# A change to a kernel

A Trainium2 kernel in Tile. Each change is traced through the code before it is run; then its result is given, and at the end why.

## The inputs

From the reference program:

~~~python
D_MODEL = 1024
BATCH = 1
SEQ = 512
DEPTH = 1
CTX_LEN = 256
GRID_W = 64
CHUNK = 64
N_DIR = 2
GLA_HEADS = 4
GLA_DK = 64
GLA_DV = 128
GLA_RANK = 16
GLA_TAU = 16.0
GLA_QK = GLA_HEADS * GLA_DK
GLA_V = GLA_HEADS * GLA_DV
GDN_HEADS = 4
GDN_DK = 128
GDN_DV = 128
GDN_QK = GDN_HEADS * GDN_DK
GDN_V = GDN_HEADS * GDN_DV
CONV_K = 3
CONV_CH = 2 * GDN_QK + GDN_V
EPS = 1e-6
SPLIT_SIZES = (GLA_QK, GLA_QK, GLA_V, GLA_V, N_DIR * GLA_RANK,
               GDN_QK, GDN_QK, GDN_V, GDN_V, N_DIR * GDN_HEADS, N_DIR * GDN_HEADS,
               2 * D_MODEL)
D_IN = sum(SPLIT_SIZES)
DEPTH_2 = 2
HEAD_DIM = 64
NSA_HEADS = 4
NSA_KV_HEADS = 1
CMP_LEN = 32
CMP_STRIDE = 16
CMP_HIDDEN = 128
SEL_BLOCK = 64
SEL_TOP = 16
NSA_WINDOW = 512
MLA_HEADS = 4
MLA_Q_RANK = 256
MLA_KV_RANK = 128
MLA_NOPE = 64
MLA_ROPE = 32
MLA_V = 64
ROPE_THETA = 10000.0
SWA_HEADS = 8
SWA_KV_HEADS = 1
SWA_WINDOW = 128
REL_BUCKETS = 32
REL_MAX_DIST = 512
N_BIAS_HEADS = NSA_HEADS + SWA_HEADS
NEG = -1e30
def setup_inputs(seed=0):
    out = dict(first_inputs(seed))
    for name, value in second_inputs(seed + 1).items():
        if name != "x":
            out[name + "_2"] = value
    return out
def setup_inputs(seed=0):
    import zlib
    import numpy as np
    out = dict(_drawn_inputs(seed))
    spreads = {}
    factors = {'c_ctx': 2.693,
     'gla_ub': 5.999,
     'gla_onorm': 4.464,
     'gdn_onorm': 4.427,
     'b_gate': 4.251,
     'mla_q_norm_2': 3.016,
     'swa_sinks_2': 6.147}
    for name, (base, spread) in spreads.items():
        noise = np.random.default_rng([zlib.crc32(name.encode()), seed]).standard_normal(out[name].shape)
        drawn = base * np.exp(spread * noise) if base else spread * noise
        out[name] = __import__('jax').numpy.asarray(drawn.astype(out[name].dtype))
    for name, factor in factors.items():
        out[name] = (out[name] * factor).astype(out[name].dtype)
    return out
~~~

## The kernel

This version passes the check below. Parts that the changes do not touch are left out, as marked.

~~~python
import math
from contextlib import ExitStack
from itertools import zip_longest
import numpy as np
import concourse.bass as bass
import concourse.tile as tile
from concourse import mybir
F32 = mybir.dt.float32
F32R = mybir.dt.float32r
I32 = mybir.dt.int32
AF = mybir.ActivationFunctionType
ALU = mybir.AluOpType
AX = mybir.AxisListType
PSUM = bass.MemoryType.PSUM
DRAM = bass.MemoryType.DRAM
P = 128
D = 1024
KT = D // P
T = 512
TC = 256
TA = T + TC
NT = T // P
NTC = TC // P
EPS = 1e-6
NEG = -1e30
# ... lines 26 to 39 left out
def const_tables_gla():
    c = {}
    s, t = np.arange(P)[:, None], np.arange(P)[None, :]
    c["diag2"] = 2.0 * np.eye(P)
    for m in (64, 32, 16, 8, 4, 2, 1):
        c[f"gl{m}"] = (s // (2 * m) == t // (2 * m)) & (s // m != t // m)
    return {k: np.ascontiguousarray(v, np.float32) for k, v in c.items()}
def const_tables_tri():
    c = {}
    s, t = np.arange(P)[:, None], np.arange(P)[None, :]
    same = s // 64 == t // 64
    c["tri_f"] = same & (s <= t)
    c["tri_b"] = same & (s >= t)
    c["tri_a"] = same
    return {k: np.ascontiguousarray(v, np.float32) for k, v in c.items()}
def t5_bucket(d):
    d = np.maximum(d, 0)
    large = 16 + (np.log(np.maximum(d, 1).astype(np.float32) / np.float32(16))
                  / np.float32(math.log(512 / 16)) * np.float32(16)).astype(np.int32)
    return np.where(d < 16, d, np.minimum(large, 31))
# ... lines 60 to 82 left out
def packed(tables):
    at, n = {}, 0
    for name, v in tables.items():
        at[name] = (n, v.shape[1])
        n += v.shape[1]
    return at, n
TABLES = (const_tables(), *const_tables_2(), const_tables_gla(), const_tables_tri())
BANKS = {"mm": "A", "sm": "EBB", "cm0": "AC", "cm1": "A", "tr": "D", "f": "B", "b": "C", "o": "D", "g": "E",
         "st": "BBCCDE", "s": "B", "ot": "C", "oo": "DE", "nv": "A", "nk": "A", "nc": "B", "nq": "A", "ng": "A", "lq": "A", "lk": "A", "gb": "AABBCCDE", "sq": "A", "mp": "AABC", "gp": "A", "lx": "AE", "ly": "B", "gt": "B", "fa": "A", "fb": "A", "fc": "A", "mt": "D", "ga": "A", "ro": "AABBCCDE"}
class K:
    def __init__(self, tc, ins, ctx, dbg=None):
        self.tc, self.nc, self.ins, self.ctx = tc, tc.nc, ins, ctx
        self.dbg = dbg or (lambda *a: None)
        self.n = 0
        self.flip = 0
        self.tables = {}
        self.turn = {}
    def pool(self, name, bufs=1, space=None, stack=None, side=None):
        kw = {} if space is None else {"space": space}
        if side:
            kw["side"] = side
        return (stack or self.ctx).enter_context(self.tc.tile_pool(name=name, bufs=bufs, **kw))
    def t(self, pool, shape, dt=F32, tag=None, bufs=None):
        self.n += 1
        kw = {} if bufs is None else {"bufs": bufs}
        return pool.tile(list(shape), dt, tag=tag or f"t{self.n}", name=f"{tag or 't'}_{self.n}", **kw)
    def one(self, stack, shape, dt=F32, side=None):
        self.n += 1
        return self.t(self.pool(f"p{self.n}", stack=stack, side=side), shape, dt)
    def ps(self, name="sm"):
        self.turn[name] = self.turn.get(name, -1) + 1
        tags = BANKS[name]
        tag = tags[self.turn[name] % len(tags)]
        return self.t(self.psum, [P, 512], F32, tag=tag, bufs=1 + (tag in "ABC"))
    def load_tables(self, which, stack=None, side=None, rows=P, t=None):
        at, n = packed(TABLES[which])
        if t is None:
            t = self.t(self.pool(f"tables{which}", stack=stack, side=side), [P, n], F32)
        self.nc.sync.dma_start(t[:rows], self.ins[f"const{which}"][:rows])
        self.tables.update({name: t[:, a:a + m] for name, (a, m) in at.items()})
    def const(self, name):
        return self.tables[name]
def mm(k, out, lhsT, rhs, start=True, stop=True, **kw):
    return k.nc.tensor.matmul(out, lhsT, rhs, start=start, stop=stop, **kw)
def tr(k, out, in_):
    return k.nc.tensor.transpose(out, in_, k.ident[:in_.shape[0], :in_.shape[0]])
def flat(ap):
    names = " ".join(f"d{i}" for i in range(len(ap.shape)))
    return ap.rearrange(f"{names} -> ({names})") if len(ap.shape) > 1 else ap
def bc(ap, shape):
    return ap.to_broadcast(shape)
def split(k, raw, hi, lo):
    k.nc.scalar.copy(hi, raw)
    k.flip += 1
    eng = k.nc.gpsimd if k.flip % 2 else k.nc.vector
    eng.tensor_tensor(lo, raw, hi.bitcast(F32), op=ALU.subtract)
class Weights:
    def __init__(self, k, src, pieces, kt=KT, width=P):
# ... lines 141 to 148 left out
        for k0 in range(0, kt, self.per):
            n = min(self.per, kt - k0)
            raw, hi, lo = (k.t(k.wpool, [P, n, width], dt, tag=tag, bufs=k.w_bufs)
                           for tag, dt in (("wraw", F32), ("whi", F32R), ("wlo", F32R)))
            for g0, g1 in gaps:
                k.nc.gpsimd.memset(raw[:, :, g0:g1], 0.0)
            for col, m, at in pieces:
                k.nc.sync.dma_start(raw[:, :, at:at + m], w[:, k0:k0 + n, col:col + m])
            split(k, raw, hi, lo)
            self.tiles.append((hi, lo))
    def __call__(self, kt, c0, n):
        return [x[:, kt % self.per, c0:c0 + n] for x in self.tiles[kt // self.per]]
def three(k, out, a, b, first, last):
    (ahi, alo), (bhi, blo) = a, b
    mm(k, out, ahi, bhi, start=first, stop=False)
    mm(k, out, ahi, blo, start=False, stop=False)
    mm(k, out, alo, bhi, start=False, stop=last)
def project(k, w, h, n=T, c0=0, tag="mm", step=T):
    ps = k.ps(tag)
    m = h[0].shape[1]
    for a in range(0, n, step):
        b = min(a + step, n)
        for kt in range(m):
            three(k, ps[:, a:b], w(kt, c0, P), [x[:, kt, a:b] for x in h], kt == 0, kt == m - 1)
    return ps[:, :n]
def by_tokens(k, w, h, tt, n, ps=None, kts=range(KT)):
    ps = k.ps("mm") if ps is None else ps
    for kt in kts:
        three(k, ps[:, :n], [x[:, kt, tt * P:tt * P + P] for x in h], w(kt, 0, n), kt == 0, kt == KT - 1)
    return ps[:, :n]
def power(k, out, x, scale, eps):
    nc = k.nc
    nc.vector.tensor_scalar(out, x, scale, eps, op0=ALU.mult, op1=ALU.add)
    nc.gpsimd.tensor_tensor(out, out, k.mhalf[:out.shape[0], :out.shape[1]], op=ALU.pow)
def rms_rows(k, pool, x, n, tag):
    nc = k.nc
    junk = k.t(pool, [P, n], F32, tag="junk", bufs=2)
    ss = k.t(pool, [P, 1], F32, tag=tag + "ss", bufs=4)
    nc.scalar.activation(junk, x, AF.Square, accum_out=ss)
    r = k.t(pool, [P, 1], F32, tag=tag + "r", bufs=4)
    power(k, r, ss, 1.0 / n, EPS)
    return r
def setup(k):
    nc = k.nc
    k.cpool = k.pool("consts")
    k.dram = k.pool("dram", space=DRAM)
    k.psum = k.pool("psum", space=PSUM)
    k.wpool = k.pool("w")
    k.w_bufs = 4
    k.ident = k.t(k.cpool, [P, P], F32)
    k.mhalf = k.t(k.cpool, [P, 32], F32)
    nc.vector.memset(k.mhalf, -0.5)
    k.ones = k.t(k.cpool, [P, P], F32)
    nc.vector.memset(k.ones, 1.0)
def load_vectors(k, stack):
    nc, ins, pool = k.nc, k.ins, k.cpool
    first = [("c", "c", 8), ("c_ctx", "c_ctx", 8)]
    rows = [("b_mod", "b_mod", 24), ("norm_g", "norm_g", 8),
            ("b_gate", "b_gate", 16), ("gla_ub", "gla_ub", 4),
            ("q_norm", "mla_q_norm_2", 4), ("kv_norm", "mla_kv_norm_2", 2),
            ("gla_onorm", "gla_onorm", 1), ("gdn_onorm", "gdn_onorm", 1)]
    k.vec = {}
    tmp = k.pool("vec", stack=stack, side="right")
# ... lines 212 to 220 left out
        ps = k.ps("st")
# ... lines 222 to 232 left out
def modulate(k, hx, hc, lhs, tab, tri, room):
    nc, ins = k.nc, k.ins
    V, A, G = nc.vector, nc.scalar, nc.gpsimd
# ... lines 236 to 256 left out
        for kt in range(KT):
# ... lines 258 to 276 left out
        ps = k.ps("st")
# ... lines 278 to 287 left out
        for v, src, (hi, lo) in ((1, cT, hc), (0, xT, hx)):
# ... lines 289 to 293 left out
def silu2(k, out, x, tmp=None):
    tmp = out if tmp is None else tmp
    k.nc.scalar.activation(tmp, x, AF.Tanh, scale=0.5)
    k.nc.vector.scalar_tensor_tensor(out, tmp, 1.0, x, op0=ALU.add, op1=ALU.mult)
def first_block(k, es):
    spill = {n: k.t(k.dram, [m, P, T], F32) for n, m in (("ma", 8), ("bg", 4), ("mb", 8))}
    spill["gt"] = k.t(k.dram, [2, 512], F32)
    win = k.ins["w_in"][0]
    with ExitStack() as e0:
        rq = k.t(k.cpool, [P, NT, 4], F32)
        op = k.pool("o", stack=e0, side="right")
        with ExitStack() as e1:
            hx = [k.one(e1, [P, KT, T], F32R) for _ in range(2)]
            big = k.pool("fb", stack=e1)
            tab = k.t(big, [P, packed(TABLES[0])[1]])
            s = {"kn": k.t(big, [P, 6, 4, P], F32), "v": k.t(big, [P, 6, 4, P], F32),
                 "kc": k.t(big, [P, 4, TC], F32), "kq": k.t(big, [P, 4, 8, P], F32), "rq": rq}
            oa = k.t(op, [P, NT, 4, P], F32, tag="o", bufs=1)
            with ExitStack() as e2:
                hc = [k.one(e2, [P, KT, TC], F32R) for _ in range(2)]
                tri = k.one(e2, [P, 3 * P])
                lhs = k.t(big, [P, KT, 2], F32)
                modulate(k, hx, hc, lhs, tab, tri, [s[n] for n in ("kn", "v", "kq")])
                with ExitStack() as e3:
                    bias_rows(k, e3)
                k.dbg("hx_hi", hx[0].bitcast(F32))
                k.dbg("hx_lo", hx[1].bitcast(F32))
                cp = k.pool("conv", stack=e2)
                with ExitStack() as e3:
                    k.load_tables(3, e3, side="right")
                    lp = k.pool("gla", stack=e3, side="right")
                    gates = small_block(k, big, lp, win, hx, hc)
                    gla(k, lp, win, hx, hc, gates, oa, 0)
                    convs(k, cp, win, hx, hc, 0, s)
                    gla(k, lp, win, hx, hc, gates, oa, 1)
                    k.dbg("oa", oa)
                convs(k, cp, win, hx, hc, 1, s)
            gp = k.pool("gdnp", stack=e1, side="right")
            gc = k.pool("gdnc", stack=e1, side="right")
            fp = k.pool("fill", stack=e1)
            ya = [k.one(e1, [P, 4, T], F32R) for _ in range(2)]
            gla_out(k, fp, win, hx, oa, ya)
            ob = k.t(op, [P, NT, 4, P], F32, tag="o", bufs=1)
            units = [gdn_prepare(k, gp, gc, gates, pp, s) for pp in range(2)]
            for pp in [0, 1, 0, 1, 0, 1]:
                ready = next(units[pp])
                if ready:
                    units[pp] = ready
            gdn_chains(k, gp, gc, gates, s, units, ob)
            fillers(k, fp, win, hx, lhs, ya, spill)
            k.dbg("rq", rq)
            k.dbg("ob", ob)
        x = k.t(k.pool("x", stack=es), [P, NT, D], F32)
        k.lpool = k.pool("layer", stack=es)
        k.nc.sync.dma_start(x, k.ins["x"][0].rearrange("(t p) d -> p t d", p=P))
        merge(k, ob, rq, spill, x)
    return x
def residual_gate(k, pool, lhs, spill):
    nc = k.nc
    ps = k.ps("mm")
    for kt in range(KT):
        for j in range(2):
            w = k.t(k.wpool, [P, 512], F32, tag="wraw", bufs=k.w_bufs)
            nc.sync.dma_start(w, k.ins["w_mod"][0, kt * P:(kt + 1) * P, 2 * D + 512 * j:2 * D + 512 * j + 512])
            mm(k, ps[32 * j:32 * j + 2], lhs[:, kt], w, kt == 0, kt == KT - 1)
    y = k.t(pool, [P, T], F32, tag="fill", bufs=2)
    for j in range(2):
        nc.vector.tensor_copy(y[32 * j:32 * j + 1], ps[32 * j:32 * j + 1])
        nc.sync.dma_start(spill["gt"][j:j + 1], y[32 * j:32 * j + 1])
def fillers(k, pool, win, hx, lhs, ya, spill):
    nc = k.nc
    for b in range(4):
        y = k.t(pool, [P, T], F32, tag="fill", bufs=2)
        silu2(k, y, project(k, Weights(k, win, [(3104 + P * b, P, 0)]), hx, T, tag='fa', step=256))
        nc.sync.dma_start(spill["bg"][b], y)
    for b in range(16):
        if b == 12:
            residual_gate(k, pool, lhs, spill)
        y = k.t(pool, [P, T], F32, tag="fill", bufs=2)
        ps = project(k, Weights(k, win, [(3632 + P * b, P, 0)]), hx, T, tag='fb', step=256)
        nc.scalar.activation(y, ps, AF.Tanh, bias=k.bgate2[:, b:b + 1], scale=0.5)
        if b < 8:
            if b % 2 == 0:
                w = Weights(k, k.ins["w_gla_out"][0], [(P * b, 256, 0)], kt=4, width=256)
            ps = project(k, w, ya, T, b % 2 * P, tag='fc', step=256)
            nc.vector.scalar_tensor_tensor(y, y, 1.0, ps, op0=ALU.add, op1=ALU.mult)
            nc.sync.dma_start(spill["ma"][b], y)
        else:
            nc.sync.dma_start(spill["mb"][b - 8], y)
def rows_out(k, mT, src, done):
    for c in range(0, D, 256):
        w = Weights(k, src, [(c, 256, 0)], width=256)
        ps = [k.ps("ro")[:, :256] for _ in range(NT)]
        for kt in (range(8),):
            for tt in range(NT):
                by_tokens(k, w, mT, tt, 256, ps[tt], kt)
        for tt in range(NT):
            done(tt, c, ps[tt])
def merge(k, ob, rq, spill, x):
    nc, ins = k.nc, k.ins
    V, A, G = nc.vector, nc.scalar, nc.gpsimd
    with ExitStack() as es:
        yb = [k.one(es, [P, 4, T], F32R) for _ in range(2)]
        mT = [k.one(es, [P, KT, T], F32R) for _ in range(2)]
        gt, bm, fg = (k.one(es, [P, D]) for _ in range(3))
        pool = k.pool("merge", stack=es)
        for pp in range(2):
            heads = slice(2 * pp, 2 * pp + 2)
            ss = k.t(pool, [P, NT, 2], F32, tag="oss", bufs=2)
            r2 = k.t(pool, [P, NT, 2], F32, tag="or2", bufs=2)
            rf = rq[:, :, heads]
            for i in range(8):
                junk = k.t(pool, [P, P], F32, tag="bjunk", bufs=2)
                A.activation(junk, ob[:, i // 2, 2 * pp + i % 2], AF.Square, accum_out=ss[:, i // 2, i % 2:i % 2 + 1])
            V.tensor_tensor(r2, rf, rf, op=ALU.mult)
            V.tensor_tensor(ss, ss, r2, op=ALU.mult)
            power(k, ss.rearrange("p t h -> p (t h)"), ss.rearrange("p t h -> p (t h)"), 1.0 / P, EPS)
            V.tensor_tensor(ss, ss, rf, op=ALU.mult)
            V.tensor_tensor(ob[:, :, heads], ob[:, :, heads], bc(ss[:, :, :, None], [P, NT, 2, P]), op=ALU.mult)
            for h in (2 * pp, 2 * pp + 1):
                y = k.t(pool, [P, T], F32, tag="y", bufs=3)
                nc.sync.dma_start(y, spill["bg"][h])
                ps = k.ps("mt")
                for i in range(NT):
                    tr(k, ps[:, i * P:(i + 1) * P], ob[:, i, h])
                y4, p4 = (a.rearrange("p (i u j) -> p i u j", u=2, j=64) for a in (y, ps))
                for u in range(2):
                    V.scalar_tensor_tensor(y4[:, :, u], p4[:, :, 1 - u], k.vec["gdn_onorm"][:, 0:1], y4[:, :, u],
                                           op0=ALU.mult, op1=ALU.mult)
                split(k, y, yb[0][:, h], yb[1][:, h])
        nc.sync.dma_start(gt, flat(spill["gt"]).partition_broadcast(P))
        nc.sync.dma_start(bm, ins["b_mod"][0, 2 * D:].partition_broadcast(P))
        nc.sync.dma_start(fg, ins["final_g"].partition_broadcast(P))
        V.tensor_tensor(gt, gt, bm, op=ALU.add)
        V.tensor_scalar(gt, gt, 0.25, None, op0=ALU.mult)
        for b2 in range(4):
            w = Weights(k, ins["w_gdn_out"][0], [(256 * b2, 256, 0)], kt=4, width=256)
            for u in range(2):
                b = 2 * b2 + u
                g, m = (k.t(pool, [P, T], F32, tag=tag, bufs=3) for tag in "gm")
                nc.sync.dma_start(g, spill["mb"][b])
                nc.sync.dma_start(m, spill["ma"][b])
                ps = project(k, w, yb, T, u * P, tag='mp')
                V.scalar_tensor_tensor(g, g, 1.0, ps, op0=ALU.add, op1=ALU.mult)
                G.tensor_tensor(m, m, g, op=ALU.add)
                split(k, m, mT[0][:, b], mT[1][:, b])
        sq = k.t(pool, [P, NT, 4], F32)
        def done(tt, c, ps):
            t = k.t(pool, [P, 256], F32, tag="rt", bufs=2)
            V.tensor_tensor(t, ps, gt[:, c:c + 256], op=ALU.mult)
            xs = x[:, tt, c:c + 256]
            (V if c == D - 256 else G).tensor_tensor(xs, xs, t, op=ALU.add)
            A.activation(t, xs, AF.Square, accum_out=sq[:, tt, c // 256:c // 256 + 1])
            if c == D - 256:
                r = k.t(pool, [P, 1], F32, tag="mr", bufs=4)
                V.tensor_reduce(r, sq[:, tt], op=ALU.add, axis=AX.X)
                power(k, r, r, 1.0 / D, EPS)
                V.scalar_tensor_tensor(x[:, tt], x[:, tt], r, fg, op0=ALU.mult, op1=ALU.mult)
        rows_out(k, mT, ins["w_o"][0], done)
def gla_out(k, pool, win, hx, oa, ya):
    nc = k.nc
    V, A, G = nc.vector, nc.scalar, nc.gpsimd
    junk = k.t(pool, [P, T], F32, tag="fill", bufs=2)[:, :P]
    ss = k.t(pool, [P, 16], F32)
    for i in range(16):
        A.activation(junk, oa[:, i // 4, i % 4], AF.Square, accum_out=ss[:, i:i + 1])
    power(k, ss, ss, 1.0 / P, EPS)
    for i in range(NT):
        V.tensor_tensor(oa[:, i], oa[:, i], bc(ss[:, 4 * i:4 * i + 4, None], [P, 4, P]), op=ALU.mult)
    for h in range(4):
        y = k.t(pool, [P, T], F32, tag="fill", bufs=2)
        silu2(k, y, project(k, Weights(k, win, [(1024 + P * h, P, 0)]), hx, T, tag='gp', step=256))
        ps = k.ps("gt")
# ... lines 467 to 470 left out
def softplus_tail(k, u, e):
    nc = k.nc
    for a, b in zip(u, e):
        nc.vector.scalar_tensor_tensor(b, a, -1.0, a, op0=ALU.mult, op1=ALU.max)
    for b in e:
        nc.scalar.activation(b, b, AF.Exp, scale=-1.0)
    for b in e:
        nc.scalar.activation(b, b, AF.Ln, bias=1.0)
def small_block(k, pool, lpool, win, hx, hc):
    nc, ins = k.nc, k.ins
    V, A, G = nc.vector, nc.scalar, nc.gpsimd
# ... lines 482 to 497 left out
    ps = k.ps()
# ... lines 499 to 503 left out
    V.tensor_scalar(beta, beta, 0.5, 0.5, op0=ALU.mult, op1=ALU.add)
# ... lines 505 to 509 left out
    V.scalar_tensor_tensor(u, u, 0.0, e, op0=ALU.max, op1=ALU.add)
# ... lines 511 to 515 left out
    ps = k.ps()
# ... lines 517 to 529 left out
    V.tensor_tensor(ekl, tot, gam, op=ALU.subtract)
    V.tensor_scalar(ekl, ekl, 0.0, None, op0=ALU.min)
# ... lines 532 to 547 left out
        ps = k.ps()
# ... lines 549 to 555 left out
def gla(k, pool, win, hx, hc, g, oa, b):
    nc, ins = k.nc, k.ins
    V, A, G = nc.vector, nc.scalar, nc.gpsimd
# ... lines 559 to 569 left out
        V.scalar_tensor_tensor(gg[d], gg[d], 0.0, cum[d], op0=ALU.min, op1=ALU.subtract)
# ... lines 571 to 574 left out
    G.tensor_tensor(cum[1], cum[1], gg[1], op=ALU.subtract)
# ... lines 576 to 584 left out
    A.activation(qT, project(k, w, hx, T, tag='ga'), AF.Copy, scale=0.125)
# ... lines 586 to 600 left out
        G.tensor_tensor(e, e, kT, op=ALU.mult)
# ... lines 602 to 683 left out
        ps = k.ps()
# ... lines 685 to 689 left out
def conv_block(k, pool, win, hx, hc, blk, y, out, bank):
    nc = k.nc
    V, A, G = nc.vector, nc.scalar, nc.gpsimd
# ... lines 693 to 712 left out
    ps = project(k, w, hx, T, tag=bank, step=256).rearrange("p (r c) -> p r c", c=64)
    A.copy(pad[:, 1:9, 1:65], ps)
    def tap(j):
        return pad[:, j // 3:j // 3 + 8, j % 3:j % 3 + 64], k.conv[:, j, blk:blk + 1]
    acc = y[:, -T:].rearrange("p (r c) -> p r c", c=64)
    part = k.t(pool, [P, T], F32, tag="th", bufs=1).rearrange("p (r c) -> p r c", c=64)
    A.activation(acc, ps, AF.Copy, scale=tap(4)[1])
# ... lines 720 to 732 left out
        V.scalar_tensor_tensor(acc, src, c, acc, op0=ALU.mult, op1=ALU.add)
    V.tensor_tensor(acc, acc, part, op=ALU.add)
# ... lines 735 to 738 left out
def by_tile(ap):
    return ap.rearrange("p (t a) (b j) -> p t (a b) j", a=2, b=2)
def convs(k, pool, win, hx, hc, pp, s):
    nc = k.nc
    V, A, G = nc.vector, nc.scalar, nc.gpsimd
    kn, v, kc, kq, rq = (s[n] for n in ("kn", "v", "kc", "kq", "rq"))
    for hd in (2 * pp, 2 * pp + 1):
        y = k.t(pool, [P, TA], F32, tag="y", bufs=2)
        conv_block(k, pool, win, hx, hc, 4 + hd, y, None, f"cm{pp}")
        rk = k.t(pool, [P, 6], F32, tag="rk", bufs=2)
        for a, n in ((0, 2), (2, 4)):
            ps = k.ps("tr")
            for t in range(n):
                tr(k, ps[:, t * P:(t + 1) * P], y[:, (a + t) * P:(a + t + 1) * P])
            for t in range(n):
                junk = k.t(pool, [P, P], F32, tag="sq", bufs=1)
                A.activation(junk, ps[:, t * P:(t + 1) * P], AF.Square, accum_out=rk[:, a + t:a + t + 1])
            power(k, rk[:, a:a + n], rk[:, a:a + n], 1.0, 4 * EPS)
            V.tensor_tensor(kn[:, a:a + n, hd], ps[:, :n * P].rearrange("p (t d) -> p t d", d=P),
                            bc(rk[:, a:a + n, None], [P, n, P]), op=ALU.mult)
            ps = k.ps("tr")
            for t in range(n):
                tr(k, ps[:, t * P:(t + 1) * P], kn[:, a + t, hd])
            if a:
                A.copy(by_tile(kq[:, hd])[:, :, 0:4:3],
                       ps.rearrange("p (t u j) -> p t u j", u=2, j=64))
            else:
                A.copy(kc[:, hd], ps[:, :n * P])
    for hd in (2 * pp, 2 * pp + 1):
        y = k.t(pool, [P, TA], F32, tag="y", bufs=2)
        conv_block(k, pool, win, hx, hc, 8 + hd, y, None, f"cm{pp}")
        for a, n in ((0, 2), (2, 4)):
            ps = k.ps("tr")
            for t in range(n):
                tr(k, ps[:, t * P:(t + 1) * P], y[:, (a + t) * P:(a + t + 1) * P])
            A.activation(v[:, a:a + n, hd], ps[:, :n * P].rearrange("p (t d) -> p t d", d=P), AF.Copy, scale=0.5)
    for hd in (2 * pp, 2 * pp + 1):
        y = k.t(pool, [P, TA], F32, tag="y", bufs=2)
        q = by_tile(kq[:, hd])[:, :, 1:3].rearrange("p t u j -> p t (u j)")
        conv_block(k, pool, win, hx, None, hd, y[:, :T], q, f"cm{pp}")
        ps = k.ps("tr")
        for t in range(NT):
            sq = k.t(pool, [P, P], F32, tag="sq", bufs=1)
            A.activation(sq, q[:, t], AF.Square)
            mm(k, ps[:, t:t + 1], sq, k.ones[:, 0:1])
        r = k.t(pool, [P, NT], F32, tag="rqh", bufs=2)
        power(k, r, ps[:, :NT], 1.0, 4 * EPS)
        for u in range(2):
            G.tensor_scalar(rq[64 - 64 * u:128 - 64 * u, :, hd], r[64 * u:64 * u + 64], 128.0 ** -0.5, 0.0,
                            op0=ALU.mult, op1=ALU.add)
def gdn_prepare(k, pool, late, g, pp, s):
    nc = k.nc
    V, A, G = nc.vector, nc.scalar, nc.gpsimd
    kc, kq = s["kc"], s["kq"]
    tags = ('g', 'f', 'b') if pp == 0 else ('tr', 'g')
    at = [0]
    def ps_(early=False):
        at[0] += 1
        return k.ps(tags[0] if early else tags[at[0] % len(tags)])
    def part(u):
        return slice(64 * u, 64 * u + 64)
    hv = "p (h t j) -> p h t j"
    KK = k.t(pool, [P, 2, 6, 64], F32, tag="KK", bufs=1)
    KQ = k.t(pool, [P, 2, 4, 64], F32, tag="KQ", bufs=1)
    ps = ps_(True)
    pv = ps[:, :256].rearrange(hv, h=2, t=2)
    for h in range(2):
        for c in range(4):
            kk = kc[:, 2 * pp + h, 64 * c:64 * c + 64]
            mm(k, pv[part(c % 2), h, c // 2], kk, kk)
    A.copy(KK[:, :, :2], pv)
    for tp in range(2):
        ps = ps_(True)
        pv = ps.rearrange(hv, h=2, t=2)
        for h in range(2):
            for t in range(2):
# ... lines 815 to 817 left out
        for u in range(2):
            A.copy(KK[part(u), :, 2 + 2 * tp:4 + 2 * tp], pv[part(u), :, :, 64 * u:64 * u + 64])
            V.tensor_copy(KQ[part(u), :, 2 * tp:2 * tp + 2], pv[part(u), :, :, 64 - 64 * u:128 - 64 * u])
    AT = k.t(pool, [P, 2, 2, 4, 64], F32, tag="AT", bufs=2)
    Ls = []
    lraw = k.t(k.dram, [2, P, 768], F32, tag="lraw", bufs=2)
    def each(name, d):
        return bc(g[name][:, :, 4 * d + 2 * pp:4 * d + 2 * pp + 2].rearrange("p t h -> p h t")[:, :, :, None],
                  [P, 2, 6, 64])
    for d in range(2):
        row = k.t(pool, [P, 2, 6, 64], F32, tag="row", bufs=2)
        for u in range(2):
            nc.sync.dma_start(row[part(u)].rearrange("p h t j -> p (h t j)"),
                              flat(g["rows"][u, 4 * d + 2 * pp:4 * d + 2 * pp + 2]).partition_broadcast(64))
        V.tensor_tensor(row, row, each("gam", d), op=ALU.subtract)
        L = k.t(pool, [P, 2, 6, 64], F32, tag="L", bufs=4)
        V.tensor_tensor(L.rearrange("p h t j -> p (h t) j"), row.rearrange("p h t j -> p (h t) j"),
                        bc(k.const("mx_" + "fb"[d])[:, None], [P, 12, 64]), op=ALU.max)
        A.activation(L, L, AF.Exp, scale=-1.0)
        G.tensor_tensor(L, L, each("beta", d), op=ALU.mult)
        V.tensor_tensor(L, L, KK, op=ALU.mult)
        nc.sync.dma_start(lraw[d], L.rearrange("p h t j -> p (h t j)"))
        Ls.append(L)
# ... lines 841 to 844 left out
    N = 112
    lt = k.t(pool, [N, 32, 32], F32, tag="lt", bufs=1)
    X = k.t(pool, [N, 32, 32], F32, tag="X", bufs=1)
# ... lines 848 to 875 left out
    for w in range(2):
        t = k.t(pool, [P, 2, 12, 32], F32, tag="row", bufs=2)
        src = inv[w]
        for q in range(4):
            (nc.sync if q % 2 else nc.scalar).dma_start(
                t[32 * q:32 * q + 32].rearrange("p d n j -> p (d n) j"),
                bass.AP(tensor=src.tensor, offset=src.offset + 24 * 1024 * q, ap=[[32, 32], [1024, 24], [1, 32]]))
        cmp.append(t)
    TT = k.t(pool, [P, 2, 2, 6, 64], F32, tag="TT", bufs=2)
    for d in range(2):
        G.tensor_tensor(TT[:, d].rearrange("p h t (b j) -> p (h t) b j", b=2),
                        bc(cmp[1][:, d, :, None, :], [P, 12, 2, 32]),
                        bc(k.const("blk2")[:, None, :, None], [P, 12, 2, 32]), op=ALU.mult)
    for tp in range(3):
        ts = slice(2 * tp, 2 * tp + 2)
        for d in range(2):
            Tm, B = (z.rearrange("p (a b) -> p a b", b=P)
                     for z in k.t(late, [P, 2, 512], F32, tag="TmB", bufs=2).rearrange("p a b -> a p b"))
            for h in range(2):
                G.tensor_tensor(Tm[:, 2 * h:2 * h + 2].rearrange("p t (q j) -> p t q j", q=4),
                                bc(cmp[0][:, d, 6 * h + 2 * tp:6 * h + 2 * tp + 2, None, :], [P, 2, 4, 32]),
                                bc(k.const("blk4")[:, None, :, None], [P, 2, 4, 32]), op=ALU.mult)
                V.tensor_tensor(B[:, 2 * h:2 * h + 2].rearrange("p t (u j) -> p t u j", u=2),
                                bc(Ls[d][:, h, ts, None, :], [P, 2, 2, 64]),
                                bc(k.const("lev").rearrange("p (u j) -> p u j", u=2)[:, None], [P, 2, 2, 64]),
                                op=ALU.mult)
            yps = ps_()[:, :256].rearrange("p (n j) -> p n j", j=64)
            for n in range(4):
                mm(k, yps[:, n], B[:, n], TT[:, d, n // 2, 2 * tp + n % 2])
            Y = k.t(late, [P, 4, 64], F32, tag="Y", bufs=2)
            A.copy(Y, yps)
            d2 = ps_()[:, :256].rearrange("p (n j) -> p n j", j=64)
            for n in range(4):
                mm(k, d2[:, n], Tm[:, n], Y[:, n])
            V.tensor_tensor(TT[:, d, :, ts], TT[:, d, :, ts], d2.rearrange("p (h t) j -> p h t j", h=2),
                            op=ALU.subtract)
            bt = g["beta"][:, ts, 4 * d + 2 * pp:4 * d + 2 * pp + 2].rearrange("p t h -> p h t")
            G.tensor_tensor(TT[:, d, :, ts], TT[:, d, :, ts], bc(bt[:, :, :, None], [P, 2, 2, 64]), op=ALU.mult)
    k.dbg(f"TT{pp}", TT)
    yield TT, AT
def gdn_chains(k, early, pool, g, s, units, ob):
    nc = k.nc
    V, A, G = nc.vector, nc.scalar, nc.gpsimd
    kn, v, kc, kq = (s[n] for n in ("kn", "v", "kc", "kq"))
    order = {"f": list(range(12)), "b": [3, 2, 1, 0] + list(range(11, 3, -1))}
    state = {}
    turn = {(0, name): [k.t(pool, [P, 2, P], F32) for _ in range(2)] for name in "fb"}
    kk, kv = (k.t(early, [P, n, 2, P], F32, tag=tag, bufs=1) for n, tag in ((3, "KK"), (2, "KQ")))
    turn[1, "f"] = [kk[:, 0], kk[:, 1]]
    turn[1, "b"] = [kv[:, 0], kv[:, 1]]
    def two(ps):
        return ps[:, :2 * P].rearrange("p (h e) -> p h e", h=2)
    def chunk(pp, step, d, name):
        TT, AT = units[pp]
        heads = slice(2 * pp, 2 * pp + 2)
        c = order[name][step]
        tl, u = c // 2, c % 2
        xi = tl - 2
        part = slice(64 * u, 64 * u + 64)
        qpart = slice(64 - 64 * u, 128 - 64 * u)
        hh = slice(4 * d + 2 * pp, 4 * d + 2 * pp + 2)
        r, vn = (k.t(pool, [P, 2, P], F32, tag=f"{tag}{pp}{name}", bufs=1) for tag in "rv")
        Sn = turn[pp, name][step % 2]
        if step > 0:
            S = state[pp, name]
            if step < 11:
                G.tensor_tensor(Sn, S, bc(g["egl"][:, u, tl, hh, None], [P, 2, P]), op=ALU.mult)
            ps = two(k.ps(name))
            for h in range(2):
# ... lines 945 to 954 left out
            if xi >= 0:
                dst = ob[qpart, xi, heads]
                if step < 8:
                    for h in range(2):
# ... lines 959 to 966 left out
        ps = two(k.ps(name))
# ... lines 968 to 995 left out
        for _ in zip_longest(*(chunk(pp, step - 4 * pp, d, name) for pp in range(2) for d, name in enumerate("fb")
                               if 0 <= step - 4 * pp < 12)):
            pass
def second_block(k, x, out):
    with ExitStack() as es:
        k.load_tables(1, es)
        bias, sbias = load_bias(k, k.pool("bias", stack=es))
        pool = k.pool("b2", stack=es)
        for l in range(2):
            layer(k, pool, l, x, bias, sbias, out if l == 1 else None)
            k.dbg(f"x{l}", x)
def bias_rows(k, es):
    nc, ins = k.nc, k.ins
    tp = k.pool("biast", stack=es)
    k.load_tables(2, es, rows=33)
    rb = k.t(tp, [12, 32], F32)
    nc.scalar.dma_start(rb, ins["rel_bias_2"])
    lhs = k.t(tp, [33, 12], F32)
    nc.vector.memset(lhs, 1.0)
    ps = k.ps()
# ... lines 1016 to 1020 left out
        row = k.t(tp, [8, T + P], F32)
# ... lines 1022 to 1032 left out
def load_bias(k, pool):
    out = []
    for many, nh, width in k.bias_dram:
        t = k.t(pool, [P, nh, width], F32)
        k.nc.sync.dma_start(t, bass.AP(tensor=many.tensor, offset=many.offset + P - 1,
                                       ap=[[width + P - 1, P], [P * (width + P), nh], [1, width]]))
        out.append(t)
    return out
# ... lines 1041 to 1043 left out
    ss = k.t(k.lpool, [P, 1], F32, tag="ss", bufs=4)
# ... lines 1045 to 1048 left out
        ps = k.ps("ot")
        for j in range(4):
            tr(k, ps[:, j * P:(j + 1) * P], xn[:, (a + j) * P:(a + j + 1) * P])
        ps = ps.rearrange("p (j t) -> p j t", t=P)
        hi, lo = (d[:, a:a + 4, tt * P:(tt + 1) * P] for d in dst)
        nc.scalar.copy(hi, ps)
        nc.vector.tensor_tensor(lo, ps, hi.bitcast(F32), op=ALU.subtract)
def layer(k, pool, l, x, bias, sbias, out):
    nc, ins = k.nc, k.ins
    V, A, G = nc.vector, nc.scalar, nc.gpsimd
    win = ins["w_in_2"][l]
    def parts():
        return [k.t(k.lpool, [P, KT, T], F32R, tag=f"h{u}", bufs=1) for u in range(2)]
# ... lines 1062 to 1078 left out
    def done(tt, c, ps):
        V.tensor_tensor(u[tt][:, c:c + 256], ps, gs[1][:, c:c + 256], op=ALU.mult)
        junk = k.t(pool, [P, 256], F32, tag="cjunk", bufs=1)
        A.activation(junk, ps, AF.Square, accum_out=sq[:, tt, c // 256:c // 256 + 1])
        if c == D - 256:
            ss = k.t(pool, [P, 1], F32, tag="ss", bufs=4)
            V.tensor_reduce(ss, sq[:, tt], op=ALU.add, axis=AX.X)
            power(k, ss, ss, 1.0 / D, 4 * EPS)
            V.scalar_tensor_tensor(x[:, tt], u[tt], ss, x[:, tt], op0=ALU.mult, op1=ALU.add)
            if out is not None:
                nc.sync.dma_start(out[tt * P:(tt + 1) * P], x[:, tt])
    rows_out(k, mT, ins["w_out_2"][l], done)
def rotated(k, pool, ps):
    V = k.nc.vector
    rope = k.const("rope")
    a, b = (k.t(pool, [P, T], F32, tag="w2k", bufs=2)[:96] for _ in range(2))
    V.tensor_tensor(a[64:], ps[64:96], rope[64:96], op=ALU.mult)
    V.tensor_tensor(b[64:], ps[96:], rope[96:], op=ALU.mult)
    V.tensor_tensor(a[64:], a[64:], b[64:], op=ALU.add)
    return a
def compress(k, pool, l, kv):
    nc, ins = k.nc, k.ins
    V, A, G = nc.vector, nc.scalar, nc.gpsimd
    pos = k.t(pool, [32, P], F32, tag="pos", bufs=1)
    nc.scalar.dma_start(pos, flat(ins["cmp_pos_2"][l]).rearrange("(r p) -> r p", p=P))
    ps = k.ps("ot")
# ... lines 1105 to 1131 left out
        ps = k.ps("ot")
# ... lines 1133 to 1137 left out
    ps = k.ps("s")
# ... lines 1139 to 1141 left out
    ps = k.ps("s")
# ... lines 1143 to 1145 left out
def gate_block(k, win, h, blk, mix):
    w = Weights(k, win, [(1708 + P * blk, P, 0)])
    silu2(k, mix[blk], project(k, w, h, tag='gb'))
def gated(k, blk, o, mix):
    k.nc.vector.tensor_tensor(mix[blk], mix[blk], o, op=ALU.mult)
def stacked(k, dst, ps, u, scale):
    a, b = (slice(64 * v, 64 * v + 64) for v in (u, 1 - u))
    k.nc.scalar.activation(dst[a], ps[a], AF.Copy, scale=scale)
    k.nc.vector.scalar_tensor_tensor(dst[b], ps[a], scale, dst[a].bitcast(F32), op0=ALU.mult, op1=ALU.subtract)
def doubled(k, hi, lo, ps, u):
    a, b = (slice(64 * v, 64 * v + 64) for v in (u, 1 - u))
    for c in (a, b):
        k.nc.scalar.copy(hi[c], ps[a])
    for c in (a, b):
        k.nc.vector.tensor_tensor(lo[c], ps[a], hi[a].bitcast(F32), op=ALU.subtract)
def scores(k, pool, pairs, mask, scale, first, acc):
    n = pairs[0][1].shape[1]
    ps = k.ps("s")
    for j, (qT, kT) in enumerate(pairs):
        mm(k, ps[:, :n], qT, kT, j == 0, j == len(pairs) - 1)
    X = k.t(pool, [P, T], F32, tag="X", bufs=6)
    k.nc.vector.tensor_tensor_reduce(X[:, :n], ps[:, :n], mask, scale=-scale, scalar=first, op0=ALU.add,
                                     op1=ALU.min, accum_out=acc)
    return X[:, :n]
def soft(k, X, acc, total):
    k.nc.scalar.activation(X, X, AF.Exp, bias=acc, scale=-1.0, accum_out=total)
def values(k, pool, o, X, norm, v, first, last):
    k.nc.vector.tensor_scalar(X, X, norm, None, op0=ALU.mult)
    n = X.shape[1] // P
    ps = k.ps("ot")
    for j in range(n):
        tr(k, ps[:, j * P:(j + 1) * P], X[:, j * P:(j + 1) * P])
    pt = k.t(pool, [P, T], F32, tag="pt", bufs=3)
    k.nc.scalar.copy(pt[:, :n * P], ps[:, :n * P])
    for j in range(n):
        mm(k, o, v(j), pt[:, j * P:(j + 1) * P], first and j == 0, last and j == n - 1)
def nsa(k, pool, l, win, h, bias, mix):
    nc, ins = k.nc, k.ins
    V, A, G = nc.vector, nc.scalar, nc.gpsimd
# ... lines 1185 to 1189 left out
    ps = project(k, Weights(k, win, [(384, 64, 0), (512, 64, 64)]), h, tag='nk')
# ... lines 1191 to 1196 left out
        ps = project(k, Weights(k, win, [(P * b, P, 0)]), h, tag='nq')
# ... lines 1198 to 1201 left out
    ps = k.ps("ot")
# ... lines 1203 to 1209 left out
    V.tensor_scalar(gate, gate, 0.5, 0.5, op0=ALU.mult, op1=ALU.add)
    for b in range(2):
        gate_block(k, win, h, b, mix)
        o = k.ps("oo")
        for i in range(NT):
# ... lines 1215 to 1217 left out
            for u in range(2):
# ... lines 1219 to 1224 left out
                X = k.t(pool, [P, 32], F32, tag="Xc", bufs=3)[:, :n]
# ... lines 1226 to 1237 left out
                    V.tensor_tensor(sm[:, 0:1], sm[:, 0:1], k.const("late")[:, :1], op=ALU.mult)
# ... lines 1239 to 1249 left out
def latent(k, pool, l, win, h, mix):
    nc, ins = k.nc, k.ins
    V, A, G = nc.vector, nc.scalar, nc.gpsimd
# ... lines 1253 to 1267 left out
        ps = k.ps("ot")
# ... lines 1269 to 1280 left out
    ps = project(k, Weights(k, win, [(1580, 64, 0), (1036, 32, 64), (1052, 16, 96), (1036, 16, 112)]), h, tag='lk')
# ... lines 1282 to 1285 left out
    for b in range(2):
# ... lines 1287 to 1302 left out
        ps = k.ps("ly")
# ... lines 1304 to 1307 left out
        for i in range(NT):
            qs = slice(i * P, (i + 1) * P)
            for u in range(2):
                mx = k.t(pool, [P, 1], F32, tag="mx", bufs=4)
                sm = k.t(pool, [P, 1], F32, tag="sum", bufs=4)
                X = scores(k, pool, [(qf[:, u, qs], kf[:, u, :(i + 1) * P])],
# ... lines 1314 to 1318 left out
def sliding(k, pool, l, win, h, sbias, mix):
    nc, ins = k.nc, k.ins
    V, A, G = nc.vector, nc.scalar, nc.gpsimd
# ... lines 1322 to 1324 left out
    for b in range(4):
        o = k.ps("oo")
        q = k.t(pool, [P, 2, T], F32R, tag="sq", bufs=1)
        ps = project(k, Weights(k, win, [(1068 + P * b, P, 0)]), h, tag='sq')
# ... lines 1329 to 1331 left out
        for i in range(NT):
# ... lines 1333 to 1338 left out
            for u in range(2):
# ... lines 1340 to 1342 left out
                X = scores(k, pool, [(q[:, u, qs], k.ck[0][:, ks]), (q[hs, u, qs], k.ck[1][hs, ks])],
# ... lines 1344 to 1354 left out
_NAMES = ['x', 'c', 'ctx', 'c_ctx', 'w_mod', 'b_mod', 'norm_g', 'w_in', 'gla_up', 'gla_ub', 'gla_onorm',
# ... lines 1356 to 1358 left out
def extra_inputs():
    c = {f"const{i}": np.concatenate(list(t.values()), axis=1) for i, t in enumerate(TABLES)}
    return {"ident": np.eye(P, dtype=np.float32), **c}
def body(tc, ins, out, dbg=None):
    with ExitStack() as es:
        k = K(tc, ins, es, dbg)
        setup(k)
        x = first_block(k, es)
        k.dbg("xf", x)
        second_block(k, x, out)
def kernel(**inputs):
# ... lines 1370 to 1374 left out
    ins = {n: nc.dram_tensor(n, a.shape, mybir.dt.from_np(a.dtype), kind="ExternalInput").ap()
           for n, a in arrays.items()}
    out = nc.dram_tensor("out", (1, T, D), F32, kind="ExternalOutput").ap()
# ... lines 1378 to 1382 left out
~~~

## The check

Each version is built for the chip and then run in the instruction-level simulator with its race detector on. The run must end, and the outputs must be finite and agree with the reference within bounds. A version can fail by a data race, a semaphore race, a deadlock, NaN or inf, wrong values, a read of memory that it has not written, or a refusal by the build. The simulator fills memory that was never written with NaN and refuses most reads of bytes that still belong to an earlier tile. Tile gives a tile its slot at its first write; tiles of one tag take their slots in the order in which the code first writes them, while other ready work may be reordered; a deadlock over slots is found when the kernel is built.

## Change 1, to the kernel above

~~~diff
--- before.py
+++ after.py
@@ -165,11 +165,12 @@
     mm(k, out, alo, bhi, start=False, stop=last)
 def project(k, w, h, n=T, c0=0, tag="mm", step=T):
     ps = k.ps(tag)
-    m = h[0].shape[1]
+    h = [x if isinstance(x, list) else [x[:, kt] for kt in range(x.shape[1])] for x in h]
+    m = len(h[0])
     for a in range(0, n, step):
         b = min(a + step, n)
         for kt in range(m):
-            three(k, ps[:, a:b], w(kt, c0, P), [x[:, kt, a:b] for x in h], kt == 0, kt == m - 1)
+            three(k, ps[:, a:b], w(kt, c0, P), [x[kt][:, a:b] for x in h], kt == 0, kt == m - 1)
     return ps[:, :n]
 def by_tokens(k, w, h, tt, n, ps=None, kts=range(KT)):
     ps = k.ps("mm") if ps is None else ps
@@ -328,7 +329,7 @@
                     gla(k, lp, win, hx, hc, gates, oa, 1)
                     k.dbg("oa", oa)
                 convs(k, cp, win, hx, hc, 1, s)
-            gp = k.pool("gdnp", stack=e1, side="right")
+            gp = k.pool("gdnp", stack=e0, side="right")
             gc = k.pool("gdnc", stack=e1, side="right")
             fp = k.pool("fill", stack=e1)
             ya = [k.one(e1, [P, 4, T], F32R) for _ in range(2)]
@@ -339,14 +340,15 @@
                 ready = next(units[pp])
                 if ready:
                     units[pp] = ready
-            gdn_chains(k, gp, gc, gates, s, units, ob)
+            gdn_chains(k, gc, gates, s, units, ob)
+            yb = gdn_gated(k, gp, gc, ob, rq, spill)
             fillers(k, fp, win, hx, lhs, ya, spill)
             k.dbg("rq", rq)
             k.dbg("ob", ob)
         x = k.t(k.pool("x", stack=es), [P, NT, D], F32)
         k.lpool = k.pool("layer", stack=es)
         k.nc.sync.dma_start(x, k.ins["x"][0].rearrange("(t p) d -> p t d", p=P))
-        merge(k, ob, rq, spill, x)
+        merge(k, yb, spill, x)
     return x
 def residual_gate(k, pool, lhs, spill):
     nc = k.nc
@@ -389,42 +391,47 @@
                 by_tokens(k, w, mT, tt, 256, ps[tt], kt)
         for tt in range(NT):
             done(tt, c, ps[tt])
-def merge(k, ob, rq, spill, x):
+def gdn_gated(k, pool, small, ob, rq, spill):
+    nc = k.nc
+    V, A, G = nc.vector, nc.scalar, nc.gpsimd
+    hi = [k.t(pool, [P, 768], F32R, tag="L", bufs=4)[:, :T] for _ in range(4)]
+    lo = [t[:, T * u:T * u + T] for t in (k.t(pool, [P, D], F32R, tag=tag, bufs=1) for tag in ("lt", "X")) for u in range(2)]
+    for pp in range(2):
+        heads = slice(2 * pp, 2 * pp + 2)
+        ss, r2 = (k.t(small, [P, NT, 2], F32, tag=tag, bufs=2) for tag in ("oss", "or2"))
+        rf = rq[:, :, heads]
+        V.tensor_tensor(r2, rf, rf, op=ALU.mult)
+        for i in (1, 2, 0, 3):
+            for h in range(2):
+                junk = k.t(small, [P, 256], F32, tag="Y", bufs=2)[:, :P]
+                A.activation(junk, ob[:, i, 2 * pp + h], AF.Square, accum_out=ss[:, i, h:h + 1])
+        V.tensor_tensor(ss, ss, r2, op=ALU.mult)
+        power(k, ss.rearrange("p t h -> p (t h)"), ss.rearrange("p t h -> p (t h)"), 1.0 / P, EPS)
+        V.tensor_tensor(ss, ss, rf, op=ALU.mult)
+        V.tensor_tensor(ob[:, :, heads], ob[:, :, heads], bc(ss[:, :, :, None], [P, NT, 2, P]), op=ALU.mult)
+        for h in (2 * pp, 2 * pp + 1):
+            y = k.t(pool, [P, 768], F32, tag="row", bufs=2)[:, :T]
+            nc.sync.dma_start(y, spill["bg"][h])
+            ps = k.ps("mt")
+            for i in range(NT):
+                tr(k, ps[:, i * P:(i + 1) * P], ob[:, i, h])
+            y4, p4 = (a.rearrange("p (i u j) -> p i u j", u=2, j=64) for a in (y, ps))
+            for u in range(2):
+                V.scalar_tensor_tensor(y4[:, :, u], p4[:, :, 1 - u], k.vec["gdn_onorm"][:, 0:1], y4[:, :, u],
+                                       op0=ALU.mult, op1=ALU.mult)
+            split(k, y, hi[h], lo[h])
+    return hi, lo
+def merge(k, yb, spill, x):
     nc, ins = k.nc, k.ins
     V, A, G = nc.vector, nc.scalar, nc.gpsimd
     with ExitStack() as es:
-        yb = [k.one(es, [P, 4, T], F32R) for _ in range(2)]
         mT = [k.one(es, [P, KT, T], F32R) for _ in range(2)]
-        gt, bm, fg = (k.one(es, [P, D]) for _ in range(3))
+        gt, fg = (k.one(es, [P, D]) for _ in range(2))
         pool = k.pool("merge", stack=es)
-        for pp in range(2):
-            heads = slice(2 * pp, 2 * pp + 2)
-            ss = k.t(pool, [P, NT, 2], F32, tag="oss", bufs=2)
-            r2 = k.t(pool, [P, NT, 2], F32, tag="or2", bufs=2)
-            rf = rq[:, :, heads]
-            for i in range(8):
-                junk = k.t(pool, [P, P], F32, tag="bjunk", bufs=2)
-                A.activation(junk, ob[:, i // 2, 2 * pp + i % 2], AF.Square, accum_out=ss[:, i // 2, i % 2:i % 2 + 1])
-            V.tensor_tensor(r2, rf, rf, op=ALU.mult)
-            V.tensor_tensor(ss, ss, r2, op=ALU.mult)
-            power(k, ss.rearrange("p t h -> p (t h)"), ss.rearrange("p t h -> p (t h)"), 1.0 / P, EPS)
-            V.tensor_tensor(ss, ss, rf, op=ALU.mult)
-            V.tensor_tensor(ob[:, :, heads], ob[:, :, heads], bc(ss[:, :, :, None], [P, NT, 2, P]), op=ALU.mult)
-            for h in (2 * pp, 2 * pp + 1):
-                y = k.t(pool, [P, T], F32, tag="y", bufs=3)
-                nc.sync.dma_start(y, spill["bg"][h])
-                ps = k.ps("mt")
-                for i in range(NT):
-                    tr(k, ps[:, i * P:(i + 1) * P], ob[:, i, h])
-                y4, p4 = (a.rearrange("p (i u j) -> p i u j", u=2, j=64) for a in (y, ps))
-                for u in range(2):
-                    V.scalar_tensor_tensor(y4[:, :, u], p4[:, :, 1 - u], k.vec["gdn_onorm"][:, 0:1], y4[:, :, u],
-                                           op0=ALU.mult, op1=ALU.mult)
-                split(k, y, yb[0][:, h], yb[1][:, h])
         nc.sync.dma_start(gt, flat(spill["gt"]).partition_broadcast(P))
-        nc.sync.dma_start(bm, ins["b_mod"][0, 2 * D:].partition_broadcast(P))
+        nc.sync.dma_start(fg, ins["b_mod"][0, 2 * D:].partition_broadcast(P))
+        V.tensor_tensor(gt, gt, fg, op=ALU.add)
         nc.sync.dma_start(fg, ins["final_g"].partition_broadcast(P))
-        V.tensor_tensor(gt, gt, bm, op=ALU.add)
         V.tensor_scalar(gt, gt, 0.25, None, op0=ALU.mult)
         for b2 in range(4):
             w = Weights(k, ins["w_gdn_out"][0], [(256 * b2, 256, 0)], kt=4, width=256)
@@ -798,8 +805,8 @@
     def part(u):
         return slice(64 * u, 64 * u + 64)
     hv = "p (h t j) -> p h t j"
-    KK = k.t(pool, [P, 2, 6, 64], F32, tag="KK", bufs=1)
-    KQ = k.t(pool, [P, 2, 4, 64], F32, tag="KQ", bufs=1)
+    KK = k.t(late, [P, 2, 6, 64], F32, tag="KK", bufs=1)
+    KQ = k.t(late, [P, 2, 4, 64], F32, tag="KQ", bufs=1)
     ps = ps_(True)
     pv = ps[:, :256].rearrange(hv, h=2, t=2)
     for h in range(2):
@@ -913,14 +920,14 @@
             G.tensor_tensor(TT[:, d, :, ts], TT[:, d, :, ts], bc(bt[:, :, :, None], [P, 2, 2, 64]), op=ALU.mult)
     k.dbg(f"TT{pp}", TT)
     yield TT, AT
-def gdn_chains(k, early, pool, g, s, units, ob):
+def gdn_chains(k, pool, g, s, units, ob):
     nc = k.nc
     V, A, G = nc.vector, nc.scalar, nc.gpsimd
     kn, v, kc, kq = (s[n] for n in ("kn", "v", "kc", "kq"))
     order = {"f": list(range(12)), "b": [3, 2, 1, 0] + list(range(11, 3, -1))}
     state = {}
     turn = {(0, name): [k.t(pool, [P, 2, P], F32) for _ in range(2)] for name in "fb"}
-    kk, kv = (k.t(early, [P, n, 2, P], F32, tag=tag, bufs=1) for n, tag in ((3, "KK"), (2, "KQ")))
+    kk, kv = (k.t(pool, [P, n, 2, P], F32, tag=tag, bufs=1) for n, tag in ((3, "KK"), (2, "KQ")))
     turn[1, "f"] = [kk[:, 0], kk[:, 1]]
     turn[1, "b"] = [kv[:, 0], kv[:, 1]]
     def two(ps):
~~~

### Trace

1. Hunks in order.
- `project`: turns each of the two operands into a list of per-`kt` [P, n] views, so `m = len(h[0])`.
- `first_block`: pool `gdnp` moves from `e1` to `e0`, right side. `gdn_chains` loses one argument. `gdn_gated` is called between `gdn_chains` and `fillers`, and `merge` takes `yb`.
- `gdn_gated`: new. It touches `ob`, `rq`, `spill["bg"]`, tags `L`, `lt`, `X`, `row` of `gdnp`, tags `oss`, `or2`, `Y` of `gdnc`, and PSUM name "mt" (tag D).
- `merge`: drops the norm and gate block, `yb` and `bm`; `fg` holds `b_mod` first and `final_g` later.
- `gdn_prepare`, `gdn_chains`: tags `KK` and `KQ` move from `gdnp` to `gdnc`.

2. `project`. For `hx`, each element is a [128, 8, 512] tile. `[x[:, kt] for kt in range(8)]` gives eight [128, 512] views, and `x[kt][:, a:b]` with step 256 gives columns 0:256 and 256:512, the same bytes as `x[:, kt, a:b]`. For `ya`, the shape is [128, 4, 512], so m = 4. For `yb = (hi, lo)`, both elements are lists of four [P, 512] views, so m = 4, matching `kt=4` of `w_gdn_out`. At kt = 0 `start` is true and at kt = 3 `stop` is true. Same operands, same flags.

3. Pool scopes. Right side order is `o` (e0), `gdnp` (e0), `gdnc` (e1). When `e1` closes, `gdnc` is on top of the right side and leaves first; `gdnp` stays until `e0` closes. `merge` runs inside `e0`, so `hi` and `lo` are still held while `project(k, w, yb, ...)` reads them. The lifetime question closes on the indentation of `merge(k, yb, spill, x)`.

4. Slot sizes. `L` was [P, 2, 6, 64] = 768 words = 3072 B and is now [P, 768]. `lt` and `X` were [112, 32, 32] = 4096 B per partition and are now [P, 1024] = 4096 B. `row` was 3072 B and stays. `Y` was [P, 4, 64] = 1024 B, now [P, 256]. No tag grows.

5. Slot turns. `L` has four slots: two for pp 0, two for pp 1, then four for `hi`. The old `L` tiles are last read in the `B[...]` products inside `gdn_prepare`, all before `gdn_chains` in program order, so they release without depending on `hi`. `lt` and `X` have one slot each; the third holder is `lo`, written after both units have finished their inversions as far as printed. `lo[0]` and `lo[1]` are the halves 0:512 and 512:1024 of the `lt` tile, `lo[2]` and `lo[3]` those of `X`. No later tile of these tags is asked for. The printed lines show no slot cycle.

6. `KK`, `KQ` in `gdnc`: [P, 3, 2, 128] = 3072 B against [P, 2, 6, 64] = 3072 B; [P, 2, 2, 128] = 2048 B against [P, 2, 4, 64] = 2048 B. `gdn_chains` asks under the same tags in the same pool that `gdn_prepare` now gets as `late`, so the sequence of holders is unchanged. Part of both functions is left out.

7. Space in `merge`. `gdnp` now stays: printed tags give AT 8192, row 6144, L 12288, lt 4096, X 4096, TT 12288, in all 47104 B. Leaving `merge` are yb 16384, bm 4096, y 6144, bjunk 1024, in all 27648 B. Growth is at least 19456 B there, but the total needs left-out tiles of `cpool` and the weight width `per`, so it cannot be formed.

8. Statistics in `gdn_gated`. `ss` is [P, 4, 2]; i runs 1, 2, 0, 3 and h runs 0, 1, so all eight columns get an `accum_out` before `V.tensor_tensor(ss, ss, r2)`. `ob` is complete after `gdn_chains`, and `rq` is filled by `convs`. The math equals the removed block. `power` uses GpSimd on SBUF only, which is legal. `junk` is write-only.

9. The gate input. `nc.sync.dma_start(y, spill["bg"][h])` for h = 0 to 3 reads the DRAM tile `spill["bg"]`. Who writes it? The tile is made in `first_block` by `k.t(k.dram, [m, P, T], F32)`, with no fill. The only printed writer is in `fillers`: `nc.sync.dma_start(spill["bg"][b], y)` for b = 0 to 3.

10. Order of the two. Before, `fillers(...)` came first and `merge(...)`, holding the read, second. Now the text is `gdn_chains(...)`, then `yb = gdn_gated(k, gp, gc, ob, rq, spill)`, then `fillers(...)`. The hunk leaves `fillers` with its bg loop where it was, and no hunk moves that loop earlier. Could dependency tracking put the write first? Dependencies follow the order in which instructions are traced: at the read no write exists, so there is no read-after-write edge. The later write becomes a write-after-read, which makes the write wait for the read.

11. Could a left-out line fill bg? `spill` is passed only to `gdn_gated`, `fillers` (and its `residual_gate`) and `merge`, all printed in full. `gla_out`, `gdn_prepare`, `gdn_chains` and `small_block` do not receive it. So at h = 0 the read meets 128 x 512 words that nothing wrote, on every schedule.

12. Effect. The DRAM tile has had no first write when its read is traced. Either the read is refused as one of unwritten memory, or NaN fill goes through `scalar_tensor_tensor` into `y`, then `split` into `hi[0]` and on to the output. The first event is the unwritten read.

13. Remaining `merge` places. `fg` is loaded with `b_mod`, added into `gt`, then reloaded with `final_g`; the reload waits for the add as write-after-read, and `done` reads `fg` later. PSUM: "mt" takes tag D as before, and `tr` fills all 512 columns before `p4` is read.

14. Weighing. Certain on every schedule: `gdn_gated` reads `spill["bg"]` ahead of its only writer. Only possible: space, from step 7. The forecast is a failure by a read of memory never written, with NaN as the alternative face of the same fault.

Verdict before the run: it reads memory that it has not written, or goes out of bounds (chance of passing: 3 in 100).

### Result

The version produced NaN or inf.

~~~text
NonfiniteError: t_5_72 has 65536 nan elements, 100%
~~~

## Trying a fix

Steps 9 to 12 found this: `gdn_gated` reads `spill["bg"][h]` before `fillers` writes it. `t_5` is `spill["bg"]`, the fifth tile after `ident`, `mhalf`, `ones` and `ma`; 65536 is 128 x 512, one whole slice. The four writes must be traced before the reads.

~~~diff
--- before.py
+++ after.py
@@ -342,4 +342,5 @@
                     units[pp] = ready
             gdn_chains(k, gc, gates, s, units, ob)
+            gdn_gates(k, fp, win, hx, spill)
             yb = gdn_gated(k, gp, gc, ob, rq, spill)
             fillers(k, fp, win, hx, lhs, ya, spill)
@@ -363,5 +364,5 @@
         nc.vector.tensor_copy(y[32 * j:32 * j + 1], ps[32 * j:32 * j + 1])
         nc.sync.dma_start(spill["gt"][j:j + 1], y[32 * j:32 * j + 1])
-def fillers(k, pool, win, hx, lhs, ya, spill):
+def gdn_gates(k, pool, win, hx, spill):
     nc = k.nc
     for b in range(4):
@@ -369,4 +370,6 @@
         silu2(k, y, project(k, Weights(k, win, [(3104 + P * b, P, 0)]), hx, T, tag='fa', step=256))
         nc.sync.dma_start(spill["bg"][b], y)
+def fillers(k, pool, win, hx, lhs, ya, spill):
+    nc = k.nc
     for b in range(16):
         if b == 12:
~~~

All four `bg` slices are now written ahead of the `gdn_gated` loads, giving a read-after-write order. No tile, tag or byte is added, and the failing version already got through the build with its space. The `fill`, weight and bank A turns keep their order among themselves. What remains is a fault that the NaN hid, in the reused `L`, `lt` and `X` slots or in `merge`; none shows in the printed lines. Chance of passing: 90 in 100.

The patched version passed the check.

The pass confirms the order: each `bg` slice is written before `gdn_gated` loads it, and the space, slots and values hold in the build and simulator (the patched version was not run on a chip). The patch cures the fault. In the traced order it gives up gating straight after `gdn_chains`, since the four `bg` projections now come first. "The four writes must be traced before the reads" asks too much: each slice only needs its own write first.

## Why change 1 failed

The deciding rule has two parts. In the simulator, memory that nothing wrote holds NaN, which comes from the check's description. Tile orders accesses to the same bytes as they are traced, so a store traced after a load of those bytes waits for that load and cannot feed it. Before the change `fillers(...)` was traced ahead of `merge(...)`, which held the loads. On a chip (not run) the gates would be whatever bytes that DRAM already held, so the output could not be trusted, since no printed line fills `bg` earlier.

The trace in hindsight. The fault was foreseen, but the kind ranked first was not the one reported. Steps 9 to 11 decided it and hold. The report was a `NonfiniteError`, and it shows nothing of the path through `y` and `hi[0]` to the output that step 12's second alternative described. Step 7, "in all 27648 B", is short: `oss` and `or2` leave too, 2 tags x 2 slots x 32 B = 128 B, so 27776 B leave and the growth over the printed tags is 19328 B, not "at least 19456 B". Step 8's "`ob` is complete after `gdn_chains`" and step 5's slot turns rest partly on left-out lines. The patched version keeps the pool moves and the list operands, which settles the space and slot doubts for the build and simulator only.

To carry over. When a consumer of a DRAM spill tile is moved ahead of another function, find the writer of the bytes that each load reads and check that this write is still traced before that load; Tile will order a later write after the read and raise no objection.
